# A change to a kernel

A Trainium2 kernel in Tile. Each change is traced through the code before it is run; then its result is given, and at the end why.

## The inputs

From the reference program:

~~~python
D_MODEL = 1024
BATCH = 1
SEQ = 512
DEPTH = 2
GRID_W = 64
CTX_LEN = 256
EPS = 1e-6
N_HEADS = 8
HEAD_DIM = 64
V_DIM = 2 * HEAD_DIM
QK_W = N_HEADS * 2 * HEAD_DIM
ATTN_W = N_HEADS * V_DIM
ROPE_HALF = HEAD_DIM // 2
ROPE_BASE = 10000.0
Q_BLOCK = 128
POOL_SIZES = (2, 4, 8, 16)
N_POOL_GROUPS = 4
POOL_W = D_MODEL
POOL_G = POOL_W // N_POOL_GROUPS
CONV_W = D_MODEL
CONV_K = 3
N_BRANCH = 3
N_MOD = 6
N_KEYS = 128
N_EXPERTS = N_KEYS * N_KEYS
PEER_HEADS = 8
PEER_TOPK = 16
PEER_QDIM = 256
PEER_HALF = PEER_QDIM // 2
PEER_CHUNK = 128
Q_OFF = 0
K_OFF = Q_OFF + QK_W
V_OFF = K_OFF + QK_W
POOL_OFF = V_OFF + ATTN_W
CIN_OFF = POOL_OFF + POOL_W
CB_OFF = CIN_OFF + CONV_W
CC_OFF = CB_OFF + CONV_W
GATE_OFF = CC_OFF + CONV_W
IN_W = GATE_OFF + N_BRANCH * D_MODEL
kernel_name = "hybrid_diffattn_pool_shortconv_peer_dit"
_drawn_inputs = setup_inputs
def setup_inputs(seed: int = 0) -> dict:
    key = jax.random.key(seed)
    ks = jax.random.split(key, 22)
    f32 = jnp.float32
    L = DEPTH
    D = D_MODEL
    def nrm(k, shape, scale):
        return jax.random.normal(k, shape, f32) * scale
    def gain(k, shape):
        return 1.0 + 0.05 * jax.random.normal(k, shape, f32)
    return {
        "x": nrm(ks[0], (BATCH, SEQ, D), 1.0),
        "c": nrm(ks[1], (BATCH, D), 1.0),
        "ctx": nrm(ks[2], (BATCH, CTX_LEN, D), 1.0),
        "c_ctx": nrm(ks[3], (D,), 1.0),
        "norm1_g": gain(ks[4], (L, D)),
        "norm2_g": gain(ks[5], (L, D)),
        "w_mod": nrm(ks[6], (L, D, N_MOD * D), 0.5 * D ** -0.5),
        "b_mod": nrm(ks[7], (L, N_MOD * D), 0.02),
        "w_in": nrm(ks[8], (L, D, IN_W), D ** -0.5),
        "q_norm_g": gain(ks[9], (L, HEAD_DIM)),
        "k_norm_g": gain(ks[10], (L, HEAD_DIM)),
        "lam_vecs": nrm(ks[11], (L, 4, HEAD_DIM), 0.1),
        "attn_norm_g": gain(ks[12], (L, V_DIM)),
        "pool_w": nrm(ks[13], (L, N_POOL_GROUPS, POOL_G, POOL_G), POOL_G ** -0.5),
        "pool_scale": gain(ks[14], (L, POOL_W)),
        "conv_w": nrm(ks[15], (L, CONV_K, CONV_W), CONV_K ** -0.5),
        "conv_out_w": nrm(ks[16], (L, CONV_W, D), CONV_W ** -0.5),
        "w_out": nrm(ks[17], (L, D, D), D ** -0.5),
        "peer_wq": nrm(ks[18], (L, D, PEER_HEADS * PEER_QDIM), D ** -0.5),
        "peer_keys": nrm(ks[19], (L, PEER_HEADS, 2, N_KEYS, PEER_HALF), PEER_HALF ** -0.5),
        "peer_u": nrm(ks[20], (L, N_EXPERTS, D), D ** -0.5),
        "peer_v": nrm(ks[21], (L, N_EXPERTS, D), PEER_HEADS ** -0.5),
    }
def setup_inputs(seed=0):
    import zlib
    import numpy as np
    out = dict(_drawn_inputs(seed))
    spreads = {}
    factors = {'norm2_g': 2.794,
     'q_norm_g': 7.742,
     'k_norm_g': 7.627,
     'lam_vecs': 3.848,
     'attn_norm_g': 5.159,
     'pool_scale': 4.116}
    for name, (base, spread) in spreads.items():
        noise = np.random.default_rng([zlib.crc32(name.encode()), seed]).standard_normal(out[name].shape)
        drawn = base * np.exp(spread * noise) if base else spread * noise
        out[name] = __import__('jax').numpy.asarray(drawn.astype(out[name].dtype))
    for name, factor in factors.items():
        out[name] = (out[name] * factor).astype(out[name].dtype)
    return out
~~~

## The kernel

This version passes the check below. Parts that the changes do not touch are left out, as marked.

~~~python
import math
from contextlib import ExitStack, contextmanager
import numpy as np
import concourse.bass as bass
import concourse.bacc as bacc
import concourse.tile as tile
from concourse import mybir
from concourse.bass_utils import run_bass_kernel_spmd
from concourse.masks import make_identity
import concourse._compat as _compat
def _warn_once_fixed(msg, *args, **kwargs):
    kwargs.pop("level", None)
_compat.warn_once_per_call_stack = _warn_once_fixed
_compat.log.warn_once_per_call_stack = _warn_once_fixed
F32 = mybir.dt.float32
F32R = mybir.dt.float32r
F16 = mybir.dt.float16
BF = mybir.dt.bfloat16
I32 = mybir.dt.int32
U32 = mybir.dt.uint32
AF = mybir.ActivationFunctionType
OP = mybir.AluOpType
AX = mybir.AxisListType
PSUM = bass.MemoryType.PSUM
P = 128
D = 1024
KT = D // P
NX, NC, NT = 512, 256, 768
DEPTH = 2
EPS = 1e-6
NH = 8
HD = 64
POOLS = (2, 4, 8, 16)
XT = NX // P
CT = NC // P
TT = XT + CT
NEG = -3.0e38
C_G1, C_G2, C_BM, C_CW, C_PS, C_AG, C_C = 0, 16, 32, 128, 176, 192, 194
N_COLS = 210
R_QG, R_KG, R_LV = 0, 64, 128
CTX = {"schedule_with_timeline_sim": True}
GS = float(2 ** 15)
class Stream:
    def __init__(self, o, n, i):
        self.o, self.n, self.i = o, n, i
        self.t0, self.nt = o // P, n // P
        self.h = self.l = None
    def sub(self, k, t):
        return self.h[:, k, t * P:(t + 1) * P], self.l[:, k, t * P:(t + 1) * P]
class Net:
    def __init__(self, tc, a, out, dbg=None):
        self.tc, self.nc, self.a, self.out, self.dbg = tc, tc.nc, a, out, dbg or {}
    @contextmanager
    def prio(self, shift):
        tc = self.tc
        p0 = tc.cur_priority
        tc.cur_priority = max(0, p0 + shift)
        base = tc.cur_priority
        yield
        tc.cur_priority = p0 + (tc.cur_priority - base)
    def pool(self, es, name, bufs=1, space=None, side=None):
        kw = {"space": space} if space is not None else {}
        if side is not None:
            kw["side"] = side
        return es.enter_context(self.tc.tile_pool(name=name, bufs=bufs, reuse_waits="tile", **kw))
    def split(self, hi, lo, src):
        self.nc.scalar.activation(hi, src, AF.Copy)
        self.nc.vector.tensor_tensor(lo, src, hi.bitcast(F32), op=OP.subtract)
    def mm3(self, ps, lh, ll, rh, rl, start, stop):
        mm = self.nc.tensor.matmul
        mm(ps, lh, rh, start=start, stop=False)
        mm(ps, lh, rl, start=False, stop=False)
        mm(ps, ll, rh, start=False, stop=stop)
    def rsqrt_small(self, pool, x, shape, tag):
        v = self.nc.vector
        y = pool.tile(shape, F32, tag=tag + "y", name=tag + "y")
        t = pool.tile(shape, F32, tag=tag + "t", name=tag + "t")
        v.tensor_scalar(t.bitcast(I32), x.bitcast(I32), 1, None, op0=OP.arith_shift_right)
        v.tensor_scalar(y.bitcast(I32), t.bitcast(I32), -1.0, float(0x5F3759DF), op0=OP.mult, op1=OP.add)
        for _ in range(3):
            v.tensor_tensor(t, y, y, op=OP.mult)
            v.scalar_tensor_tensor(t, t, -0.5, x, op0=OP.mult, op1=OP.mult)
            v.scalar_tensor_tensor(y, t, 1.5, y, op0=OP.add, op1=OP.mult)
        return y
    def rsqrt_wide(self, pool, src, scale, shape, tag):
        nc = self.nc
        m = pool.tile(shape, F32, tag=tag + "m", name=tag + "m")
        y = pool.tile(shape, F32, tag=tag + "y", name=tag + "y")
        t = pool.tile(shape, F32, tag=tag + "t", name=tag + "t")
        nc.scalar.activation(y, src, AF.Abs_reciprocal_sqrt, scale=scale, bias=self.eps[:shape[0]])
        nc.vector.tensor_scalar(m, src, -0.5 * scale, -0.5 * EPS, op0=OP.mult, op1=OP.add)
        nc.vector.tensor_tensor(t, y, y, op=OP.mult)
        nc.vector.tensor_tensor(t, t, m, op=OP.mult)
        nc.vector.scalar_tensor_tensor(y, t, 1.5, y, op0=OP.add, op1=OP.mult)
        return y
    def load_w(self, src, kts, cols):
        hi, lo = [], []
        step = min(4, kts)
        for k0 in range(0, kts, step):
            raw = self.wpool.tile([P, step, cols], F32, tag="wraw", name="wraw", bufs=3)
            self.nc.sync.dma_start(raw, src[:, k0 * cols:(k0 + step) * cols].rearrange("p (k c) -> p k c", c=cols))
            h = self.wpool.tile([P, step, cols], F32R, tag="whi", name="whi", bufs=self.wbufs)
            lw = self.wpool.tile([P, step, cols], F32R, tag="wlo", name="wlo", bufs=self.wbufs)
# ... lines 104 to 108 left out
    def sub(self, w, cb):
        return [x[:, cb * P:(cb + 1) * P] for x in w[0]], [x[:, cb * P:(cb + 1) * P] for x in w[1]]
    def proj_t(self, pp, w, streams, kts=KT, tag="mm"):
        res = []
        for s in streams:
            ps = pp.tile([P, s.n], F32, tag=tag, name="mm")
            for k in range(kts):
                self.mm3(ps, w[0][k], w[1][k], s.h[:, k], s.l[:, k], k == 0, k == kts - 1)
            res.append((ps, s))
        return res
    def col(self, base, l, per, j):
        c = base + per * l + j
        return self.cols[:, c:c + 1]
    def consts(self, cp):
        nc, a = self.nc, self.a
        self.ident = cp.tile([P, P], F32, name="ident")
        make_identity(nc, self.ident)
        self.identr = cp.tile([P, P], F32R, name="identr")
        nc.scalar.activation(self.identr, self.ident, AF.Copy)
        self.ones = cp.tile([P, P], F32, name="ones")
        nc.vector.memset(self.ones, 1.0)
        self.eps = cp.tile([P, 1], F32, name="eps")
        nc.vector.memset(self.eps, EPS)
        self.cols = cp.tile([P, N_COLS], F32, name="cols")
        nc.sync.dma_start(self.cols, a["cols"])
        self.csil = cp.tile([P, KT, 2], F32, name="csil")
        nc.scalar.activation(self.csil.rearrange("p a b -> p (a b)"), self.cols[:, C_C:C_C + 16], AF.Silu)
        self.edge = cp.tile([P, 4, 16], F32, name="edge")
        nc.sync.dma_start(self.edge.rearrange("p a b -> p (a b)"), a["edge"])
        self.modT = [cp.tile([P, 48, 2], F32, name=f"modT{l}") for l in range(DEPTH)]
        self.neglam = [cp.tile([P, 1], F32, name=f"nlam{l}") for l in range(DEPTH)]
        self.agc = [cp.tile([P, 1], F32, name=f"agc{l}") for l in range(DEPTH)]
        self.a1 = [cp.tile([P, KT, 2], F32, name=f"a1_{l}") for l in range(DEPTH)]
        self.a2 = [cp.tile([P, KT, 2], F32, name=f"a2_{l}") for l in range(DEPTH)]
    def rotary(self, l, pool):
        nc, a = self.nc, self.a
        lam_init = 0.8 - 0.6 * math.exp(-0.3 * l)
        rows = pool.tile([P, 384], F32, name="rows")
        r = a["rows"]
        nc.sync.dma_start(rows, bass.AP(tensor=r.tensor, offset=r.offset + 384 * l, ap=[[0, P], [1, 384]]))
        cs = pool.tile([P, XT, 2, 32], F32, name="cs")
        nc.sync.dma_start(cs.rearrange("p a b c -> p (a b c)"), a["rope"])
        lv = rows[:, R_LV:R_LV + 256].rearrange("p (a b) -> p a b", b=HD)
        pr = pool.tile([P, 2, HD], F32, name="pr")
        nc.vector.tensor_tensor(pr, lv[:, 0::2], lv[:, 1::2], op=OP.mult)
        sm = pool.tile([P, 2], F32, name="lsm")
        nc.vector.tensor_reduce(sm, pr, axis=AX.X, op=OP.add)
        nc.scalar.activation(sm, sm, AF.Exp)
        df = pool.tile([P, 1], F32, name="ldf")
# ... lines 158 to 160 left out
        rc = pool.tile([P, 2, XT, HD], F32, name="rc")
        rs = pool.tile([P, 2, XT, HD], F32, name="rs")
# ... lines 163 to 171 left out
    def modulation(self, l, parts, mp, pp):
        nc, a = self.nc, self.a
        for s in parts:
            row = mp.tile([P, 512], F32, name="mrow", bufs=1)
            nc.gpsimd.memset(row, 0.0)
            ps = pp.tile([P, 512], F32, tag="mm", name="mps")
            for kh in range(4):
                ws = []
                for g in range(4):
                    w = mp.tile([P, 2, 512], F32, name="mw", bufs=self.mbufs)
# ... lines 182 to 190 left out
            pt = pp.tile([P, 4, P], F32, tag="mm", name="mpt")
# ... lines 192 to 203 left out
    def norm(self, l, s, h, ag, mi, name, nat=None, between=None, side=None):
        nc = self.nc
        n = s.n
        with ExitStack() as es:
            np_ = self.pool(es, "nrm" + name, side=side)
            pp = self.pool(es, "nrmp" + name, space=PSUM, side=side)
            ps = pp.tile([P, n], F32, name="nps")
            for k in range(KT):
                sq = np_.tile([P, n], F32, name="nsq", bufs=2)
# ... lines 213 to 217 left out
            if nat is not None:
                rows, q0 = nat
                nrow = np_.tile([P, n // P - q0, D], F32, name="nrow")
            for k in range(KT):
                t = np_.tile([P, n], F32, name="nt", bufs=2)
# ... lines 223 to 226 left out
                if nat is not None:
                    f = np_.tile([P, n - q0 * P], F32, name="nfull", bufs=2)
                    nc.scalar.activation(f, t[:, q0 * P:], AF.Identity, bias=b)
                    tr = pp.tile([P, n - q0 * P], F32, name="ntr", bufs=2)
# ... lines 231 to 235 left out
    def qkv(self, l, streams, kinds):
        nc, a = self.nc, self.a
        with ExitStack() as es:
# ... lines 239 to 242 left out
            for hp in range(NH // 2):
                for kind in kinds:
                    w = self.load_w(a["w_in"][l, {"q": 0, "k": 4, "v": 8}[kind] + hp], KT, 256)
                    for s in streams:
                        if l == DEPTH - 1 and s.i and kind == "q":
                            continue
                        for u in range(s.nt // 2):
                            ps = pm.tile([P, 2, 256], F32, tag="mm", name="qk")
# ... lines 251 to 254 left out
                            if kind == "v":
                                vh = ap_.tile([P, 2, 2, P], F32R, tag="vh", name="vh")
                                vl = ap_.tile([P, 2, 2, P], F32R, tag="vl", name="vl")
# ... lines 258 to 266 left out
    def qk_tile(self, l, ap_, pt_, i, hp, s, u, ps, rot):
# ... lines 268 to 270 left out
        sq = ap_.tile([P, 8, HD], F32, tag="qt", name="sq")
        nc.scalar.activation(sq, psg, AF.Square)
        ss = ap_.tile([P, 8], F32, tag="ss", name="ss")
# ... lines 274 to 276 left out
        y = ap_.tile([P, 8, HD], F32, tag="qy", name="qy")
        nc.vector.tensor_tensor(y, psg, r[:, :, None].to_broadcast([P, 8, HD]), op=OP.mult)
        z = ap_.tile([P, 8, HD], F32, tag="qz", name="qz")
        y4 = y.rearrange("p (t g) c -> p t g c", t=2)
        z4 = z.rearrange("p (t g) c -> p t g c", t=2)
        if s.i == 0:
            t1 = ap_.tile([P, 8, HD], F32, tag="qt", name="qt")
# ... lines 284 to 294 left out
        st = ap_.tile([P, 2, 2, 2 * P], F32R, tag="st", name="st")
        if i == 0:
            zz = ap_.tile([P, 4, 4, HD], F32R, tag="zz", name="zz")
# ... lines 298 to 302 left out
        else:
            zz = ap_.tile([P, 8, 2, HD], F32R, tag="zz", name="kk")
            kl = ap_.tile([P, 8, HD], F32R, tag="kl_", name="kl_")
# ... lines 306 to 308 left out
        for t in range(2):
            tr = pt_.tile([P, 4, P], F32R, tag="tr", name="tr")
# ... lines 311 to 316 left out
        if i == 1:
            sl = ap_.tile([P, 2, 2 * P], F32R, tag="sl", name="sl")
            tr = pt_.tile([P, 4, P], F32R, tag="tr", name="tr")
# ... lines 320 to 325 left out
    def attend(self, l, es, parts, side=None):
# ... lines 327 to 331 left out
        for s, k0, nk in parts:
            qs, ks = slice(s.o, s.o + s.n), slice(k0 * P, (k0 + nk) * P)
            for h in range(NH):
                q = ap_.tile([P, 2, s.n], F32R, tag="hq", name="hq")
                nc.gpsimd.dma_start(q, self.qd[l][h][:, :, qs])
                k = ap_.tile([P, 2, nk * P], F32R, tag="hk", name="hk")
                nc.gpsimd.dma_start(k, self.kd[l][h][:, :, ks])
                kl = ap_.tile([P, nk * P], F32R, tag="hkl", name="hkl")
                nc.gpsimd.dma_start(kl, self.ld[l][h][:, ks])
                v = [ap_.tile([P, nk, P], F32R, tag=f"hv{x}", name=f"hv{x}") for x in range(2)]
# ... lines 342 to 344 left out
    def head(self, l, ap_, pss, pt_, q, k, kl, v, h, s, nk):
        nc, nq = self.nc, s.nt
        A = []
        for qt in range(nq):
            qc = qt * P
            at = ap_.tile([P, nk * P], F32, tag="a", name="at", bufs=6)
            A.append(at)
            for i in range(2):
                sc = pss.tile([P, nk * P], F32, tag="sc", name="sc")
# ... lines 354 to 359 left out
                mx = ap_.tile([P, 1], F32, tag="mx", name="mx", bufs=4)
                nc.vector.tensor_reduce(mx, sc, axis=AX.X, op=OP.max)
                nc.vector.tensor_scalar(mx, mx, -(HD ** -0.5), None, op0=OP.mult)
                p_ = ap_.tile([P, nk * P], F32, tag="p", name="p", bufs=2)
                sm = ap_.tile([P, 1], F32, tag="smx", name="smx", bufs=4)
                nc.scalar.activation(p_, sc, AF.Exp, bias=mx, scale=HD ** -0.5, accum_out=sm)
                rc = ap_.tile([P, 1], F32, tag="rcx", name="rcx", bufs=4)
# ... lines 367 to 372 left out
        po = pt_.tile([P, nq * P], F32, tag="po", name="po")
        for kt in range(nk):
            tr = pt_.tile([P, nq * P], F32, tag="tr", name="tr2")
            for qt in range(nq):
                nc.tensor.transpose(tr[:, qt * P:(qt + 1) * P], A[qt][:, kt * P:(kt + 1) * P], self.ident)
            th = ap_.tile([P, nq * P], F32R, tag="th", name="th", bufs=2)
            tl = ap_.tile([P, nq * P], F32R, tag="tl", name="tl", bufs=2)
            self.split(th, tl, tr)
            self.mm3(po, v[0][:, kt], v[1][:, kt], th, tl, kt == 0, kt == nk - 1)
        ot = ap_.tile([P, nq * P], F32, tag="ot", name="ot", bufs=2)
        nc.scalar.activation(ot, po, AF.Copy)
        nc.scalar.dma_start(self.od[l][h * P:(h + 1) * P, s.o:s.o + s.n], ot)
    def attn_gate(self, l, s, pp):
        nc, a = self.nc, self.a
        with ExitStack() as es:
            gp = self.pool(es, f"rg{l}{s.i}", 2)
            sel = gp.tile([P, NH, NH], F32, name="sel", bufs=1)
# ... lines 390 to 392 left out
            selb = gp.tile([NH, NH, P], F32, name="selb", bufs=1)
            nc.vector.tensor_copy(selb, self.ident[:NH, :NH][:, :, None].to_broadcast([NH, NH, P]))
            o = gp.tile([P, NH, s.n], F32, name="ol", bufs=1)
            ss = pp.tile([P, s.n], F32, tag="mm", name="hss")[:NH]
            for j in range(NH):
                nc.sync.dma_start(o[:, j], self.od[l][j * P:(j + 1) * P, s.o:s.o + s.n])
                t = gp.tile([P, s.n], F32, tag="osq", name="osq")
                nc.scalar.activation(t, o[:, j], AF.Square)
                nc.tensor.matmul(ss, sel[:, j], t, start=j == 0, stop=j == NH - 1)
            R = self.rsqrt_wide(gp, ss, 1.0 / P, [NH, s.n], "hr")
            for c in range(4):
                w = self.load_w(a["w_in"][l, 28 + c], KT, 256)
                for cb in range(2):
                    j = 2 * c + cb
                    ps = self.proj_t(pp, self.sub(w, cb), [s])[0][0]
                    g = gp.tile([P, s.n], F32, tag="rg", name="rg")
                    nc.scalar.activation(g, ps, AF.Sigmoid)
                    q = gp.tile([P, s.n], F32, tag="rq", name="rq")
                    nc.sync.dma_start(q, self.pd[l][j * P:(j + 1) * P, s.o:s.o + s.n])
                    rb = pp.tile([P, s.n], F32, tag="mm", name="hrb")
# ... lines 413 to 417 left out
    def pooling(self, l, streams, pp):
        nc, a = self.nc, self.a
        with ExitStack() as es:
            bp = self.pool(es, f"pl{l}{streams[0].i}", 2)
            for gi, win in enumerate(POOLS):
                lo_, hi_ = win // 2, win - 1 - win // 2
                w = self.load_w(a["w_in"][l, 12 + gi], KT, 256)
                Q = []
                for s in streams:
                    q = Stream(s.o, s.n, s.i)
                    q.h = bp.tile([P, 2, s.n], F32R, tag=f"ph{s.i}", name="ph", bufs=1)
                    q.l = bp.tile([P, 2, s.n], F32R, tag=f"pl{s.i}", name="pl", bufs=1)
                    Q.append(q)
                for cb in range(2):
                    for (ps, s), q in zip(self.proj_t(pp, self.sub(w, cb), streams), Q):
                        m = s.n
                        u = bp.tile([P, m + 16], F32, tag="pu", name="pu")
# ... lines 435 to 438 left out
                        while step < win:
                            ln -= step
                            c2 = bp.tile([P, m + 16], F32, tag="ps", name="psum2", bufs=3)
# ... lines 442 to 448 left out
                        d = bp.tile([P, m], F32, tag="pd", name="pd")
# ... lines 450 to 453 left out
                for cb in range(2):
                    for ps, s in self.proj_t(pp, self.sub(wg, cb), streams):
                        g = bp.tile([P, s.n], F32, tag=f"pg{s.i}", name="pg", bufs=2)
# ... lines 457 to 465 left out
    def conv(self, l, s, pp, z):
        nc, a = self.nc, self.a
        m = s.n
        with ExitStack() as es:
            cp = self.pool(es, f"cv{l}{s.i}", 2)
            for c in range(4):
                zs, ys = [], []
                w = self.load_w(a["w_in"][l, 16 + c], KT, 256)
                for cb in range(2):
                    ps = self.proj_t(pp, self.sub(w, cb), [s])[0][0]
                    zt = cp.tile([P, m + 2], F32, tag="z", name="z", bufs=2)
# ... lines 477 to 481 left out
                for cb in range(2):
# ... lines 483 to 485 left out
                    y = cp.tile([P, m], F32, tag="y", name="y", bufs=2)
# ... lines 487 to 496 left out
    def conv_gate(self, l, s, pp, gp, c, bufs):
        w = self.load_w(self.a["w_in"][l, 36 + c], KT, 256)
        g = []
        for cb in range(2):
            t = gp.tile([P, s.n], F32, tag="cg", name="cg", bufs=bufs)
            self.nc.scalar.activation(t, self.proj_t(pp, self.sub(w, cb), [s])[0][0], AF.Sigmoid)
            g.append(t)
        return g
    def conv_out(self, l, s, pp, z, m, gates):
        nc, a = self.nc, self.a
        with ExitStack() as es:
            zp = self.pool(es, f"co{l}{s.i}", 1)
            for c in range(4):
                g = gates[2 * c:2 * c + 2] if gates else self.conv_gate(l, s, pp, zp, c, 3)
                w = self.load_w(a["conv_out_w"][l, c], KT, 256)
                for cb in range(2):
                    j, t = 2 * c + cb, g[cb]
                    q = zp.tile([P, s.n], F32, tag="cq", name="cq", bufs=3)
# ... lines 515 to 518 left out
    def out_proj(self, l, s, pp, m, h):
        nc, a = self.nc, self.a
        with ExitStack() as es:
            op_ = self.pool(es, f"op{l}{s.i}", 2)
            for c in range(4):
                w = self.load_w(a["w_out"][l, c], KT, 256)
                for cb in range(2):
                    j = 2 * c + cb
                    t = op_.tile([P, s.n], F32, name="oht")
# ... lines 528 to 532 left out
    def top16(self, mp, s, vals, idx, n):
        v = self.nc.vector
        v.max(out=vals[:, 0:8], in_=s)
        v.max_index(out=idx[:, 0:8], in_max=vals[:, 0:8], in_values=s)
        r = mp.tile([P, n], F32, tag=f"mr{n}", name="mr", bufs=2)
        v.match_replace(out=r, in_to_replace=vals[:, 0:8], in_values=s, imm_value=NEG)
        v.max(out=vals[:, 8:16], in_=r)
        v.max_index(out=idx[:, 8:16], in_max=vals[:, 8:16], in_values=r)
    def keys(self, l, y, mp, pp, sp, tv, ti):
        nc, a = self.nc, self.a
        keys = mp.tile([P, 16, P], F32, name="keys", bufs=1)
        nc.sync.dma_start(keys.rearrange("p a b -> p (a b)"), a["keysT"][l])
        for c in range(8):
            w = self.load_w(a["wq"][l, c], KT, 256)
            for cb in range(2):
                hi = 2 * c + cb
                for ps, s in self.proj_t(pp, self.sub(w, cb), [y]):
                    q = mp.tile([P, s.n], F32, tag="rq", name="rq")
                    nc.scalar.activation(q, ps, AF.Copy)
                    for t in range(s.nt):
                        sc = sp.tile([P, P], F32, tag="rsc", name="rsc")
                        nc.tensor.matmul(sc, q[:, t * P:(t + 1) * P], keys[:, hi], start=True, stop=True)
                        self.top16(mp, sc, tv[t][:, hi], ti[t][:, hi], P)
    def pick(self, mp, tv, ti):
# ... lines 557 to 559 left out
        tf = mp.tile([P, 2, 16, 8], F16, name="tf")
        for i in range(2):
            v.tensor_copy(tf[:, i], ti[:, i::2].rearrange("p h k -> p k h"))
        cand = mp.tile([P, 8, 10, 8], F32, name="cand")
# ... lines 564 to 568 left out
        top = mp.tile([P, 8, 16], F32, name="top")
        pos = mp.tile([P, 8, 16], U32, name="pos")
        for h in range(8):
            self.top16(mp, cand[:, h].rearrange("p a b -> p (a b)"), top[:, h], pos[:, h], 80)
        e = mp.tile([P, 8, 16], F32, name="ge")
        v.tensor_tensor(e, top, top[:, :, 0:1].to_broadcast([P, 8, 16]), op=OP.subtract)
        nc.scalar.activation(e, e, AF.Exp)
        z = mp.tile([P, 8], F32, name="gz")
        v.tensor_reduce(z, e, axis=AX.X, op=OP.add)
        v.reciprocal(z, z)
        g = mp.tile([P, 16, 8], F32, name="gg")
        v.tensor_tensor(g, e.rearrange("p h k -> p k h"), z[:, None].to_broadcast([P, 16, 8]), op=OP.mult)
        ri = mp.tile([P, 128], I32, name="ri")
        ci = mp.tile([P, 128], I32, name="ci")
# ... lines 583 to 585 left out
        rf = mp.tile([P, 128], F32, name="rf")
        cf = mp.tile([P, 128], F32, name="cf")
        v.tensor_copy(rf, ri)
        v.tensor_copy(cf, ci)
        last = mp.tile([P, 128], F32, name="last")
        v.scalar_tensor_tensor(last, rf, 9.0, cf, op0=OP.is_equal, op1=OP.mult)
        j1 = mp.tile([P, 128], F32, name="j1")
        v.tensor_scalar(j1, rf, -1.0, 0.0, op0=OP.add, op1=OP.max)
        j1h = mp.tile([P, 128], F16, name="j1h")
        v.tensor_tensor(j1h, j1, last, op=OP.add)
        j2 = mp.tile([P, 128], F32, name="j2")
        v.tensor_tensor(j2, cf, last, op=OP.subtract)
        v.tensor_scalar(rf, rf, 1.0, 8.0, op0=OP.is_equal, op1=OP.mult)
        j2h = mp.tile([P, 128], F16, name="j2h")
        v.tensor_tensor(j2h, j2, rf, op=OP.add)
        picked = []
        for i, j in ((0, j1h), (1, j2h)):
            eq = mp.tile([P, 16, 128], F16, tag="eq", name="eq", bufs=1)
# ... lines 604 to 608 left out
            o = mp.tile([P, 128], F32, name=f"pk{i}")
# ... lines 610 to 612 left out
    def slots_t(self, mp, sp, sl, c, i1, i2, g):
        nc = self.nc
        tr = sp.tile([P, 3, P], F32, tag="rsc", name="rtr")
        for x, src in enumerate((i1, i2, g)):
            nc.tensor.transpose(tr[:, x], src, self.ident)
        for x in range(2):
            nc.scalar.activation(sl[x][:, c:c + P], tr[:, x], AF.Copy)
        gs = mp.tile([P, P], F32, name="gs")
        nc.scalar.activation(gs, tr[:, 2], AF.Copy, scale=GS)
        nc.scalar.activation(sl[2][:, c:c + P], gs, AF.Copy)
        nc.vector.tensor_tensor(sl[3][:, c:c + P], gs, sl[2][:, c:c + P], op=OP.subtract)
    def gates(self, l, mp, pp, sl, b, iota8, gd):
        nc = self.nc
        v = nc.vector
        st = mp.tile([P, P, 32], F32, name="gst", bufs=2)
        for q in range(4):
            t0 = b * 32 + q * 8
            A = mp.tile([P, P, 8], F16, name="gA", bufs=2)
            E = mp.tile([P, P, 8], F16, name="gE", bufs=2)
            B = [mp.tile([P, P, 8], F16, name=f"gB{x}", bufs=2) for x in range(2)]
            ex = lambda x: sl[x][:, None, t0:t0 + 8].to_broadcast([P, P, 8])
            v.tensor_tensor(A, iota8, ex(0), op=OP.is_equal)
            v.tensor_tensor(E, iota8, ex(1), op=OP.is_equal)
            for x in range(2):
                v.tensor_tensor(B[x], E, ex(2 + x), op=OP.mult)
            for u in range(2):
                ps = pp.tile([P, 4, P], F32, tag="gps", name="gps")
                for t in range(4):
                    for x in range(2):
                        nc.tensor.matmul(ps[:, t], A[:, :, 4 * u + t], B[x][:, :, 4 * u + t], start=x == 0, stop=x == 1)
                o = q * 8 + u * 4
                nc.scalar.activation(st[:, :, o:o + 4], ps.rearrange("p t i -> p i t"), AF.Copy, scale=1.0 / GS)
        nc.scalar.dma_start(gd[b], st.rearrange("p i t -> p (i t)"))
    def hidden(self, l, y, up, uq, ahead):
        nc, a = self.nc, self.a
        for c in range(32):
            ge = up.tile([P, 4, y.n], F32, name="ge", bufs=2)
            for e in range(4):
                with self.prio(-ahead):
                    raw = up.tile([P, KT, P], F32, name="uraw", bufs=3)
                    nc.sync.dma_start(raw.rearrange("p k e -> p (k e)"), a["uT"][l, 4 * c + e])
                    uh = up.tile([P, KT, P], F32R, name="uh", bufs=2)
                    ul = up.tile([P, KT, P], F32R, name="ul", bufs=2)
                    self.split(uh, ul, raw)
                hid = uq.tile([P, y.n], F32, name="hid", bufs=2)
                for k in range(KT):
                    self.mm3(hid, uh[:, k], ul[:, k], y.h[:, k], y.l[:, k], k == 0, k == KT - 1)
                with self.prio(-ahead):
                    nc.scalar.activation(ge[:, e], hid, AF.Gelu_apprx_tanh)
            with self.prio(-ahead):
                nc.scalar.dma_start(self.hidd[c][:, :4 * y.n], ge.rearrange("p e t -> p (e t)"))
    def weigh(self, n, va, C):
        nc, nb = self.nc, n // 32
        Wh, Wl = [], []
        for c in range(self.EC * C, self.EC * C + self.EC):
            G = va.tile([P, nb, 4, 32], F32, name="G", bufs=2)
            src = self.gd[0:nb].rearrange("b p (c x) -> p b c x", c=32)[:, :, c]
            nc.sync.dma_start(G.rearrange("p b i t -> p b (i t)"), src)
            ge = va.tile([P, 4, n], F32, name="gel", bufs=2)
            nc.sync.dma_start(ge.rearrange("p e t -> p (e t)"), self.hidd[c][:, :4 * n])
            for e in range(4):
                gv = ge[:, e].rearrange("p (b t) -> p b t", t=32)
                nc.vector.tensor_tensor(gv, gv, G[:, :, e], op=OP.mult)
                wh = va.tile([P, n], F32R, name="wh", bufs=4 * self.EC + 2)
                wl = va.tile([P, n], F32R, name="wl", bufs=4 * self.EC + 2)
                self.split(wh, wl, ge[:, e])
                Wh.append(wh)
                Wl.append(wl)
        return Wh, Wl
    def values(self, l, n, va, vf, vb, vq, acc, last):
        nc, a, EC = self.nc, self.a, self.EC
        for C in range(32 // EC):
            Wh, Wl = self.weigh(n, va, C)
            for dq in range(4):
                V = []
                for c in range(EC * C, EC * C + EC):
                    first = C == 0 and dq == 0
                    p_, nr, ns = (vf, 1, EC) if first else (vb, 3, EC + 2)
                    raw = p_.tile([P, 4, 256], F32, name="vraw", bufs=nr)
                    nc.sync.dma_start(raw.rearrange("p e d -> p (e d)"), a["v"][l, c, dq])
                    vh = p_.tile([P, 4, 256], F32R, name="vh", bufs=ns)
                    vl = p_.tile([P, 4, 256], F32R, name="vl", bufs=ns)
                    self.split(vh, vl, raw)
                    V += [(vh[:, e], vl[:, e]) for e in range(4)]
                for db in range(2):
                    j = 2 * dq + db
                    ps = vq.tile([P, n], F32, name="dps", bufs=3)
                    for e in range(4 * EC):
                        self.mm3(ps, V[e][0][:, db * P:(db + 1) * P], V[e][1][:, db * P:(db + 1) * P], Wh[e], Wl[e],
                                 e == 0, e == 4 * EC - 1)
                    if C == 0:
                        nc.vector.tensor_copy(acc[:, j, :n], ps)
                    else:
                        nc.vector.tensor_tensor(acc[:, j, :n], ps, acc[:, j, :n], op=OP.add)
                    if C == 32 // EC - 1:
                        last(j)
    def gathered(self, l, tiles, gp, gq, nat, late):
        nc, a = self.nc, self.a
        def fetch(t, idx, s):
            r = gp.tile([P, D], F32, tag="row", name="row", bufs=3)
            nc.gpsimd.indirect_dma_start(out=r, out_offset=None, in_=a[t],
                                         in_offset=bass.IndirectOffsetOnAxis(ap=idx[:, s:s + 1], axis=0))
            return r
        for row, idx, g, hsrc, i, dst in tiles:
            with self.prio(late):
                x = gp.tile([P, D], F32, name="gx", bufs=1)
                nc.sync.dma_start(x, nat[row:row + P, :])
                acc = gp.tile([P, D], F32, name="gacc", bufs=2)
                for h in range(8):
                    hid = gp.tile([P, 16], F32, name="ghid", bufs=2)
                    for k in range(16):
                        r = fetch("peer_u", idx, h * 16 + k)
                        junk = gp.tile([P, D], BF, name="gjunk", bufs=1)
                        nc.vector.scalar_tensor_tensor(out=junk, in0=r, scalar=1.0, in1=x, op0=OP.mult, op1=OP.mult,
                                                       accum_out=hid[:, k:k + 1])
                    w = gp.tile([P, 16], F32, name="gw", bufs=2)
                    nc.scalar.activation(w, hid, AF.Gelu_apprx_tanh)
                    nc.vector.tensor_tensor(w, w, g[:, h * 16:h * 16 + 16], op=OP.mult)
                    for k in range(16):
                        r = fetch("peer_v", idx, h * 16 + k)
                        if h == 0 and k == 0:
                            nc.vector.tensor_scalar(acc, r, w[:, k:k + 1], None, op0=OP.mult)
                        else:
                            nc.vector.scalar_tensor_tensor(acc, r, w[:, k:k + 1], acc, op0=OP.mult, op1=OP.add)
            for k in range(KT):
                tr = gq.tile([P, P], F32, tag="gtr", name="gtr", bufs=1)
                nc.tensor.transpose(tr, acc[:, k * P:(k + 1) * P], self.ident)
                t = gp.tile([P, P], F32, name="ghs", bufs=2)
                nc.sync.dma_start(t, hsrc[k * P:(k + 1) * P])
                nc.vector.scalar_tensor_tensor(t, tr, self.modT[l][:, 40 + k, i:i + 1], t, op0=OP.mult, op1=OP.add)
                nc.sync.dma_start(dst[k * P:(k + 1) * P], t)
    def load_norm(self, l, s, hsrc, between=None):
        with ExitStack() as es:
            hp = self.pool(es, f"h{l}{s.i}")
            h = hp.tile([P, KT, s.n], F32, name="h")
            for k in range(KT):
                self.nc.sync.dma_start(h[:, k], hsrc[k * P:(k + 1) * P, s.o:s.o + s.n])
            self.norm(l, s, h, self.a1, 0, f"a{l}{s.i}", between=between)
    def run(self):
        nc, tc, a = self.nc, self.tc, self.a
        dt = lambda name, shape=(D, NT): tc.dram_tile(list(shape), F32, name=name)
        L = range(DEPTH)
# ... lines 755 to 760 left out
        self.natd = [dt("natd0", (NC, D)), dt("natd1", (P, D))]
        self.gd = dt("gd", (NX // 32, P, P * 32))
        self.hidd = dt("hidd", (32, P, 4 * NX))
        self.EC = 2
# ... lines 765 to 773 left out
    def parts(self, es, name, s, side=None):
        p = self.pool(es, name, side=side)
        s.h = p.tile([P, KT, s.n], F32R, tag="hi", name="hi")
        s.l = p.tile([P, KT, s.n], F32R, tag="lo", name="lo")
        return p
# ... lines 779 to 818 left out
    def mixers(self, l, s, pp, xp, order, attn=None):
        z, m, gates = Stream(s.o, s.n, s.i), Stream(s.o, s.n, s.i), []
        with ExitStack() as es:
            for c in order:
# ... lines 823 to 831 left out
                elif c == "k":
                    gp = self.pool(es, f"cg{l}{s.i}")
                    for i in range(4):
                        gates += self.conv_gate(l, s, pp, gp, i, KT)
                else:
                    self.parts(es, f"m{l}{s.i}", m)
                    self.conv_out(l, s, pp, z, m, gates)
            self.dump(f"merged{l}", m)
            h = xp.tile([P, KT, s.n], F32, tag="hi", name="hmid")
            self.out_proj(l, s, pp, m, h)
        return h
    def gather_pools(self, l):
        ges = ExitStack()
        return ges, (self.pool(ges, f"gs{l}", 1, side="right"), self.pool(ges, f"ga{l}", 1, side="right"),
                     self.pool(ges, f"gaq{l}", 1, PSUM, side="right"))
    def gather(self, l, pools, mp, tv, ti, rows, cols, i, late):
        nc = self.nc
        small, gp, gq = pools
        i1, i2, g = self.pick(mp, tv, ti)
        ix = small.tile([P, P], I32, name=f"ix{rows}")
        gk = small.tile([P, P], F32, name=f"gk{rows}")
        if l:
            nc.vector.tensor_scalar(i2, i2, float(l * P * P), None, op0=OP.add)
        nc.vector.scalar_tensor_tensor(ix, i1, float(P), i2, op0=OP.mult, op1=OP.add)
        nc.vector.tensor_copy(gk, g)
        dst = self.hout if l == 0 else self.out
        self.gathered(l, [(rows, ix, gk, self.hmid[l][:, cols], i, dst[:, cols])], gp, gq, self.natd[l], late)
    def ranks(self, mp):
        self.rank = mp.tile([P, 16, P], F16, name="rank")
        self.nc.gpsimd.iota(self.rank, pattern=[[1, 16], [0, P]], base=0, channel_multiplier=0, allow_small_or_imprecise_dtypes=True)
    def ctx_ffn(self, l, h):
        R = "right"
        ges, pools = self.gather_pools(l)
        w0 = self.wpool, self.wbufs
        with ExitStack() as es:
            tp = self.pool(es, f"tvc{l}", side=R)
            tv = [tp.tile([P, 16, 16], F32, name=f"tv{t}") for t in range(CT)]
            ti = [tp.tile([P, 16, 16], U32, name=f"ti{t}") for t in range(CT)]
            with ExitStack() as e1:
                self.wpool, self.wbufs = self.pool(e1, f"wpc{l}", side=R), 2
                Y = Stream(NX, NC, 1)
# ... lines 873 to 878 left out
            with ExitStack() as e1:
                mp = self.pool(e1, f"pkc{l}", 1, side=R)
                self.ranks(mp)
                for t in range(CT):
                    c = NX + t * P
                    self.gather(l, pools, mp, tv[t], ti[t], t * P, slice(c, c + P), 1, 40000)
        self.wpool, self.wbufs = w0
        return ges
    def ffn(self, l, ges, e3, h):
        nc = self.nc
        Y = Stream(0, NX, 0)
        e2, eu = ExitStack(), ExitStack()
        nd = XT if l == 0 else XT - 1
        n = nd * P
        if nd < XT:
            ges, pools = self.gather_pools(l)
        yp = self.pool(e2, f"yn{l}", side="right")
        up, uq = self.pool(eu, f"up{l}", side="right"), self.pool(eu, f"uq{l}", 1, PSUM, side="right")
        Y.h = yp.tile([P, KT, NX], F32R, name="yh")
        Y.l = yp.tile([P, KT, NX], F32R, name="yl")
        self.norm(l, Y, h, self.a2, 3, f"b{l}0", nat=(self.natd[l], nd) if nd < XT else None)
        e3.close()
        with ExitStack() as e5:
            tp, sp = self.pool(e5, f"tv{l}"), self.pool(e5, f"rs{l}", 2, PSUM)
            tv = [tp.tile([P, 16, 16], F32, name=f"tv{t}") for t in range(XT)]
            ti = [tp.tile([P, 16, 16], U32, name=f"ti{t}") for t in range(XT)]
            sl = [tp.tile([P, NX], F16, name=f"sl{x}") for x in range(4)]
# ... lines 906 to 909 left out
            with ExitStack() as e6:
                mp, pp = self.pool(e6, f"pk{l}", 1), self.pool(e6, f"pkp{l}", 2, PSUM)
                iota8 = mp.tile([P, P, 8], F16, name="iota8")
# ... lines 913 to 916 left out
                for t in range(nd):
                    i1, i2, g = self.pick(mp, tv[t], ti[t])
                    self.slots_t(mp, sp, sl, t * P, i1, i2, g)
                    for b in range(4):
                        self.gates(l, mp, pp, sl, 4 * t + b, iota8, self.gd)
        Yd = Stream(0, n, 0)
        Yd.h, Yd.l = Y.h[:, :, :n], Y.l[:, :, :n]
        self.hidden(l, Yd, up, uq, 12000)
        with ExitStack() as es:
            va, vq = self.pool(es, f"va{l}"), self.pool(es, f"vq{l}", 1, PSUM)
            vf = self.pool(es, f"vf{l}")
            eu.close()
            e2.close()
            eh = ExitStack()
            acc = self.pool(eh, f"acc{l}", side="right").tile([P, KT, n], F32, name="acc")
            vb = self.pool(es, f"vb{l}")
            if l == 0:
                self.mbufs = 4
# ... lines 935 to 937 left out
            def last(j):
                ht = vb.tile([P, n], F32, name="fh", bufs=2)
                nc.sync.dma_start(ht, self.hmid[l][j * P:(j + 1) * P, 0:n])
                nc.vector.scalar_tensor_tensor(acc[:, j], acc[:, j], self.modT[l][:, 40 + j, 0:1], ht, op0=OP.mult, op1=OP.add)
                dst = self.out if l == DEPTH - 1 else self.hout
                nc.sync.dma_start(dst[j * P:(j + 1) * P, 0:n], acc[:, j])
            self.values(l, n, va, vf, vb, vq, acc, last)
        return ges, eh, acc
    def dump(self, name, *ts):
        if name in self.dbg:
            d = self.dbg[name]
            for t in ts:
                if isinstance(t, Stream):
                    t = (t.h.bitcast(F32), t.o)
                elif not isinstance(t, tuple):
                    t = (t, 0)
                n = t[0].shape[2]
                if t[1] < d.shape[1]:
                    self.nc.sync.dma_start(d[:, t[1]:t[1] + n].rearrange("(k p) t -> p k t", p=P), t[0])
def layouts(inp):
    f = lambda x: np.ascontiguousarray(np.asarray(x))
    I = {k: np.asarray(v) for k, v in inp.items()}
# ... lines 960 to 985 left out
def tables():
    nf = 16
    inv = np.float32(10000.0) ** (-np.arange(nf, dtype=np.float32) / np.float32(nf))
    t = np.arange(NX)
    ang = np.concatenate([(t // 64).astype(np.float32)[:, None] * inv, (t % 64).astype(np.float32)[:, None] * inv], axis=1)
    cs = np.stack([np.cos(ang), np.sin(ang)], axis=1).astype(np.float32)
    edge = np.ones((4, 16), np.float32)
    for i, w in enumerate(POOLS):
        lo, hi = w // 2, w - 1 - w // 2
        for t in range(lo):
            edge[i, t] = w / (t + hi + 1)
        for t in range(hi):
            edge[i, 8 + t] = w / (lo + hi - t)
    return {"rope": np.ascontiguousarray(cs.reshape(XT, P, 64).transpose(1, 0, 2).reshape(P, XT * 64)),
            "edge": np.ascontiguousarray(np.broadcast_to(edge.reshape(1, 64), (P, 64)))}
def kernel(**inputs):
    nc = bacc.Bacc("TRN2", target_bir_lowering=False, num_devices=1)
    arrays = layouts(inputs)
    a = {k: nc.dram_tensor(k, v.shape, F32, kind="ExternalInput").ap() for k, v in arrays.items()}
    out = nc.dram_tensor("out", (D, NX), F32, kind="ExternalOutput").ap()
    with tile.TileContext(nc, **CTX) as tc:
        Net(tc, a, out).run()
    r = run_bass_kernel_spmd(nc, [arrays], core_ids=[0])
    return np.ascontiguousarray(r.results[0]["out"].T)[None]
~~~

## The check

Each version is built for the chip and then run in the instruction-level simulator with its race detector on. The run must end, and the outputs must be finite and agree with the reference within bounds. A version can fail by a data race, a semaphore race, a deadlock, NaN or inf, wrong values, a read of memory that it has not written, or a refusal by the build. The simulator fills memory that was never written with NaN and refuses most reads of bytes that still belong to an earlier tile. Tile gives a tile its slot at its first write; tiles of one tag take their slots in the order in which the code first writes them, while other ready work may be reordered; a deadlock over slots is found when the kernel is built. The race detector takes semaphore waits and drains, with what follows from them, as order. Queue order serves between TensorE's matmuls and transposes, except in the row-tile case below; on another engine it does not order a compute instruction's write after an earlier compute instruction's read, whatever the distance. It also counts as data races, when nothing orders them, two engines on one PSUM bank and 32-partition quadrant, reads included; two matmuls from different row tiles of one tiling mode into one bank and quadrant; and two Pool instructions in which different Q7 cores both read or both write the same 16 partitions, the cores being counted from each operand's start partition. A wait on an engine's compute instruction covers its earlier compute instructions. Most reads of SBUF or PSUM bytes last written under another tensor's name are refused, padding included.

## Change 1, to the kernel above

~~~diff
--- before.py
+++ after.py
@@ -633,8 +633,9 @@
             ex = lambda x: sl[x][:, None, t0:t0 + 8].to_broadcast([P, P, 8])
             v.tensor_tensor(A, iota8, ex(0), op=OP.is_equal)
             v.tensor_tensor(E, iota8, ex(1), op=OP.is_equal)
-            for x in range(2):
-                v.tensor_tensor(B[x], E, ex(2 + x), op=OP.mult)
+            v.tensor_tensor(B[0], E, ex(2), op=OP.mult)
+            for t in range(8):
+                nc.scalar.activation(B[1][:, :, t], E[:, :, t], AF.Copy, scale=sl[3][:, t0 + t:t0 + t + 1])
             for u in range(2):
                 ps = pp.tile([P, 4, P], F32, tag="gps", name="gps")
                 for t in range(4):
@@ -643,10 +644,11 @@
                 o = q * 8 + u * 4
                 nc.scalar.activation(st[:, :, o:o + 4], ps.rearrange("p t i -> p i t"), AF.Copy, scale=1.0 / GS)
         nc.scalar.dma_start(gd[b], st.rearrange("p i t -> p (i t)"))
-    def hidden(self, l, y, up, uq, ahead):
+    def hidden(self, l, y, up, uq, kept, ahead):
         nc, a = self.nc, self.a
         for c in range(32):
-            ge = up.tile([P, 4, y.n], F32, name="ge", bufs=2)
+            late = c - 32 + len(kept)
+            ge = kept[late] if late >= 0 else up.tile([P, 4, y.n], F32, name="ge", bufs=2)
             for e in range(4):
                 with self.prio(-ahead):
                     raw = up.tile([P, KT, P], F32, name="uraw", bufs=3)
@@ -660,16 +662,21 @@
                 with self.prio(-ahead):
                     nc.scalar.activation(ge[:, e], hid, AF.Gelu_apprx_tanh)
             with self.prio(-ahead):
-                nc.scalar.dma_start(self.hidd[c][:, :4 * y.n], ge.rearrange("p e t -> p (e t)"))
-    def weigh(self, n, va, C):
+                if late < 0:
+                    nc.scalar.dma_start(self.hidd[c][:, :4 * y.n], ge.rearrange("p e t -> p (e t)"))
+    def weigh(self, n, va, cs, kept):
         nc, nb = self.nc, n // 32
         Wh, Wl = [], []
-        for c in range(self.EC * C, self.EC * C + self.EC):
+        for c in cs:
             G = va.tile([P, nb, 4, 32], F32, name="G", bufs=2)
             src = self.gd[0:nb].rearrange("b p (c x) -> p b c x", c=32)[:, :, c]
             nc.sync.dma_start(G.rearrange("p b i t -> p b (i t)"), src)
-            ge = va.tile([P, 4, n], F32, name="gel", bufs=2)
-            nc.sync.dma_start(ge.rearrange("p e t -> p (e t)"), self.hidd[c][:, :4 * n])
+            k = c - 32 + len(kept)
+            if k >= 0:
+                ge = kept[k]
+            else:
+                ge = va.tile([P, 4, n], F32, name="gel", bufs=2)
+                nc.sync.dma_start(ge.rearrange("p e t -> p (e t)"), self.hidd[c][:, :4 * n])
             for e in range(4):
                 gv = ge[:, e].rearrange("p (b t) -> p b t", t=32)
                 nc.vector.tensor_tensor(gv, gv, G[:, :, e], op=OP.mult)
@@ -679,13 +686,14 @@
                 Wh.append(wh)
                 Wl.append(wl)
         return Wh, Wl
-    def values(self, l, n, va, vf, vb, vq, acc, last):
+    def values(self, l, n, va, vf, vb, vq, acc, kept, last):
         nc, a, EC = self.nc, self.a, self.EC
-        for C in range(32 // EC):
-            Wh, Wl = self.weigh(n, va, C)
+        chunks = [range(c, c + EC) for c in range(32 - EC, -1, -EC)]
+        for C, cs in enumerate(chunks):
+            Wh, Wl = self.weigh(n, va, cs, kept)
             for dq in range(4):
                 V = []
-                for c in range(EC * C, EC * C + EC):
+                for c in cs:
                     first = C == 0 and dq == 0
                     p_, nr, ns = (vf, 1, EC) if first else (vb, 3, EC + 2)
                     raw = p_.tile([P, 4, 256], F32, name="vraw", bufs=nr)
@@ -902,7 +910,7 @@
             tp, sp = self.pool(e5, f"tv{l}"), self.pool(e5, f"rs{l}", 2, PSUM)
             tv = [tp.tile([P, 16, 16], F32, name=f"tv{t}") for t in range(XT)]
             ti = [tp.tile([P, 16, 16], U32, name=f"ti{t}") for t in range(XT)]
-            sl = [tp.tile([P, NX], F16, name=f"sl{x}") for x in range(4)]
+            sl = [tp.tile([P, NX], F32 if x == 3 else F16, name=f"sl{x}") for x in range(4)]
             with ExitStack() as e6:
                 self.wpool, self.wbufs = self.pool(e6, f"wpk{l}"), 4
                 mp, pp = self.pool(e6, f"ky{l}", 2), self.pool(e6, f"kyp{l}", 2, PSUM)
@@ -921,8 +929,10 @@
                         self.gates(l, mp, pp, sl, 4 * t + b, iota8, self.gd)
         Yd = Stream(0, n, 0)
         Yd.h, Yd.l = Y.h[:, :, :n], Y.l[:, :, :n]
-        self.hidden(l, Yd, up, uq, 12000)
         with ExitStack() as es:
+            kp = self.pool(es, f"kept{l}")
+            kept = [kp.tile([P, 4, n], F32, name=f"kept{k}") for k in range(3 if l else 0)]
+            self.hidden(l, Yd, up, uq, kept, 12000)
             va, vq = self.pool(es, f"va{l}"), self.pool(es, f"vq{l}", 1, PSUM)
             vf = self.pool(es, f"vf{l}")
             eu.close()
@@ -941,7 +951,7 @@
                 nc.vector.scalar_tensor_tensor(acc[:, j], acc[:, j], self.modT[l][:, 40 + j, 0:1], ht, op0=OP.mult, op1=OP.add)
                 dst = self.out if l == DEPTH - 1 else self.hout
                 nc.sync.dma_start(dst[j * P:(j + 1) * P, 0:n], acc[:, j])
-            self.values(l, n, va, vf, vb, vq, acc, last)
+            self.values(l, n, va, vf, vb, vq, acc, kept, last)
         return ges, eh, acc
     def dump(self, name, *ts):
         if name in self.dbg:
~~~

### Trace

**Step 1. Hunks in order.**
- `gates`: `B[1]` moves from one VectorE `tensor_tensor` to eight ScalarE `activation(..., AF.Copy, scale=...)` calls, touching `gE`, `gB1` and `sl[3]`.
- `hidden`: takes `kept`; the last `len(kept)` chunks write `kept[late]` and skip the store to `hidd`.
- `weigh`: takes a range `cs`, and uses `kept[k]` instead of loading `gel` for those chunks.
- `values`: walks the chunks downwards through `chunks`; the expert loop uses `cs`.
- `ffn`: `sl[3]` becomes F32; a left pool `kept{l}` opens before `hidden`, with 3 tiles at l=1 and none at l=0; `hidden` moves inside `es`.

**Step 2. Values of the new `B[1]`.** The old line gave `B[1][p,i,t] = E[p,i,t] * sl[3][p,t0+t]`. The new one takes, for t=0, column `t0`; for t=3, column `t0+3`; for t=7, column `t0+7`. Each is a `[P,1]` operand applied per partition, so the formula is unchanged. At the last trip of b=15, q=3, t0 = 15*32+24 = 504 and the last column is 511, inside NX=512. All eight t of `gB1` are written before the matmuls read `B[1][:, :, 4*u+t]`, which covers 0..7 over u=0,1.

**Step 3. Legality of the operand.** Is a pointer scale allowed with Copy? The Trainium skill says an ACTIVATE takes scale and bias as immediates or per-partition `[128,1]` pointers. It mentions separate operand handling for Copy without forbidding a pointer scale. No bias pointer is passed. The scale is fp32, which is what the dtype edit provides. Input and output are F16 in SBUF with a 16-byte step, at offsets of 2t bytes, a multiple of the element size. ScalarE is fp32 internally, so a product with E in {0,1} is rounded once to F16, as the old `sl[3]` was. A small risk remains in the builder's handling of Copy.

**Step 4. `sl[3]` in F32.** Its printed writer is `nc.vector.tensor_tensor(sl[3][:, c:c + P], gs, sl[2][:, c:c + P], op=OP.subtract)`. With F32 output, the difference is kept unrounded to F16. `slots_t` runs for tile t before `gates` with `4*t+b`, so columns t*128..t*128+127 exist before t0 = t*128+b*32+q*8 is read. At l=1, nd=3, both writer and reader stop at column 383. Lines 906 to 909 are left out and are not judged.

**Step 5. Ordering in `gates`.** ScalarE now reads `E`, while VectorE reads it for `B[0]`; both only read. `gE` has two slots: trip q=2 rewrites trip q=0's slot. Is that write held behind the eight activations? The slot's release depends on all accessors, ScalarE's included, and Tile emits those waits. The same holds for `gB1`, whose writer is now ScalarE and whose reader is TensorE. The neighbouring ScalarE instruction is the PSUM evacuation to `st`, in another tile. No PSUM bank gains an accessor.

**Step 6. Indices in `hidden` and `weigh`.** At l=0, `len(kept)` is 0: `late = c-32` runs from -32 to -1, so every chunk is stored, and `k` is always negative. At l=1: c=0 gives late=-29; c=28 gives -1 and is stored; c=29, 30, 31 give 0, 1, 2 and stay in SBUF. In `weigh`, c=28 gives k=-1 and loads `hidd[28]`, written this layer; c=29 gives `kept[0]`; c=31 gives `kept[2]`. No stale layer-0 chunk of `hidd` is read. Shapes agree: both are `[P,4,n]` with n=384, `nb`=12, 12*32=384. All four `ge[:, e]` slices are written, so no NaN bytes are read.

**Step 7. In-place product.** `gv` overwrites the kept tile with the gated value. Does any chunk get multiplied twice? `chunks` is range(30,32), range(28,30), ..., range(0,2): 16 disjoint pairs, so once each.

**Step 8. `values` pairing.** C=0 has cs = 30, 31. `Wh` holds 30's four then 31's four; `V` appends in the same order from `a["v"][l, c, dq]`. A middle trip C=7 has cs=16, 17; C=15 has 0, 1. `C == 0` still initialises `acc`, and `C == 32 // EC - 1` is 15, still the final trip for `last(j)`. Only the summation order differs, an fp32 rounding matter. `wh` has 10 slots for 8 live tiles, as before.

**Step 9. Cycles.** At l=0 the first chunk now needs `hidd[30]` and `hidd[31]`, the last stores. Could `gel` loads block those stores? `hidden` draws on `up`, `uq` and `y`, none released by `values`; its tiles do not wait for `va`. At l=1 `kept` may lie on bytes of the closed `e5` pools, so the Gelu of c=29 may wait for picks and gates. Those use `tv`, `sl`, `pk` and their PSUM pools, none fed by `hidden`. The graph stays acyclic. The two `hid` slots stall without holding anything that `gates` needs.

**Step 10. Pool stack and lifetimes.** `kp` opens left after `e5` closes, then `va`, `vf`; `eu` and `e2` close on the right, in the old order. `es` holds `kp` until `values` ends. At l=0 `kp` is opened with no tile; nothing printed says an empty pool is refused, which stays a small unknown.

**Step 11. Space.** At l=1 before `eu.close()`: `va` = 12288+12288+15360+15360 = 55296; `vf` = 20480; kept = 3*6144 = 18432; `yp` = 32768; `up` = 12288+12288+8192+8192 = 40960. Sum: 167936. The passing l=0 has `va` 73728, `vf` 20480, `yp` 32768, `up` 45056: 172032. The gather pools at l=1 hold one `ix`/`gk` pair. So l=1 lies below a printed total that fits, apart from unseen outer pools. After `vb` (48128) and `acc` (12288), l=1's sum of `va`, `vf`, kept, `vb` and `acc` is 154624, again below l=0's 159744. `sl[3]` adds 1024 bytes inside `e5`, which is smaller than the later phase.

**Step 12. Weighing.** No fault was followed to a failure. The riskiest new access is the read of `kept[k]` in `weigh` in place of the DRAM round trip; it is closed by `ge = kept[late] if late >= 0 else ...` with the same index formula, and by Tile tracking the tile. Left over are the Copy with a pointer scale and the empty pool, both probably accepted. The forecast is that it passes.

Verdict before the run: it passes the check (chance of passing: 86 in 100).

### Result

The version passed the check.

## Why change 1 passed

A near version produced NaN or inf:

~~~text
NonfiniteError: hidd_77 has 262144 nan elements, 100%
~~~

From that version to this one:

~~~diff
--- before.py
+++ after.py
@@ -648,6 +648,6 @@
         nc, a = self.nc, self.a
         for c in range(32):
-            k = c - 32 + len(kept)
-            ge = kept[k] if k >= 0 else up.tile([P, 4, y.n], F32, name="ge", bufs=2)
+            late = c - 32 + len(kept)
+            ge = kept[late] if late >= 0 else up.tile([P, 4, y.n], F32, name="ge", bufs=2)
             for e in range(4):
                 with self.prio(-ahead):
@@ -663,5 +663,5 @@
                     nc.scalar.activation(ge[:, e], hid, AF.Gelu_apprx_tanh)
             with self.prio(-ahead):
-                if k < 0:
+                if late < 0:
                     nc.scalar.dma_start(self.hidd[c][:, :4 * y.n], ge.rearrange("p e t -> p (e t)"))
     def weigh(self, n, va, cs, kept):
~~~

The easiest place to break was the test after the inner loops of `hidden`, which decides whether a chunk is stored. Between the computation of the chunk's index and that test stands `for k in range(KT):`, the loop around `mm3`.

In the near version the index itself was called `k`. It was right when `ge` was chosen, but Python leaves a loop variable at its last value, so at `if k < 0` it was 7. The store `nc.scalar.dma_start(self.hidd[c]...)` was then emitted for no chunk, in either layer. `weigh` still loaded `self.hidd[c]`, and the check fills unwritten memory with NaN. The message fits: `hidd_77` is 100% NaN over 262144 elements, which is 128 * 2048, one chunk of `[P, 4 * NX]` at n=512. That points to layer 0, likely its first load; at n=384 a load would cover 196608.

In this version the index is `late`, which no loop in `hidden` rebinds. At layer 0 `late` runs from -32 to -1 and every chunk is stored; at layer 1 chunks 29, 30 and 31 stay in `kept`. `weigh` also names its index `k`, but has no inner `k` loop. The deciding rule is Python's scoping, seen in the code; the message confirms it.

On a chip. No chip run of this version is shown, and a pass in the simulator leaves that open.

The trace in hindsight. Step 6 decided it: its values of `late` and the chunks stored or kept recount correctly, and so do the byte sums of step 11. It did not ask whether the name survives to `if late < 0`, past the loops over `e` and `k`; that was the live risk, and step 12 named the `kept[k]` read in `weigh` instead. The pass settles that the build and simulator accept Copy with a pointer scale and `kp` without tiles at layer 0, the doubts of steps 3 and 10. It also settles that the unseen outer pools fit, which step 11 could not add up. The passing version has no second fault that the trace named.

To carry over. When an edit computes a loop-dependent index and tests it again after inner Python loops, check that no inner loop variable has the same name. A store skipped that way leaves its later reader unwritten memory.
